# A change to a kernel

A Trainium2 kernel in raw Bass. Each change is traced through the code before it is run; then its result is given, and at the end why.

## The inputs

From the reference program:

~~~python
D_MODEL = 1024
BATCH = 1
SEQ = 256
DEPTH = 2
GRID_W = 64
CTX_LEN = 256
HEAD_DIM = 64
N_Q_HEADS = 8
N_KV_HEADS = 2
Q_PER_KV = N_Q_HEADS // N_KV_HEADS
D_ATTN = N_Q_HEADS * HEAD_DIM
D_KV = N_KV_HEADS * HEAD_DIM
WINDOW = 128
BLOCK = 128
ROPE_THETA = 10000.0
D_SSM = D_MODEL // 2
SSM_GROUP = 16
N_SSM_GROUPS = D_SSM // SSM_GROUP
SSM_STATE = 64
D_IN = D_ATTN + 2 * D_KV + D_SSM + 2 * D_MODEL
D_FF = 2816
N_EXPERTS = 8
TOP_K = 2
D_FF_EXPERT = 3584
N_DENSE = (DEPTH + 1) // 2
N_MOE = DEPTH // 2
RMS_EPS = 1e-6
NEG_INF = -1e30
kernel_name = 'hybrid_dit_window_gqa_s5_moe'
_drawn_inputs = setup_inputs
def setup_inputs(seed: int = 0) -> dict:
    key = jax.random.key(seed)
    ks = iter(jax.random.split(key, 40))
    f32 = jnp.float32
    def nrm(shape, s):
        return s * jax.random.normal(next(ks), shape, f32)
    D = D_MODEL
    G, P, H = N_SSM_GROUPS, SSM_STATE, SSM_GROUP
    n_idx = jnp.arange(P, dtype=f32)
    return {
        'x': nrm((BATCH, SEQ, D), 1.0),
        'c': nrm((BATCH, D), 1.0),
        'ctx': nrm((BATCH, CTX_LEN, D), 1.0),
        'c_ctx': nrm((D,), 1.0),
        'w_mod': nrm((DEPTH, D, 6 * D), 0.5 * D ** -0.5),
        'b_mod': nrm((DEPTH, 6 * D), 0.02),
        'norm_g': 1.0 + nrm((DEPTH, 4, D), 0.02),
        'w_in': nrm((DEPTH, D, D_IN), D ** -0.5),
        'attn_sink': nrm((DEPTH, N_Q_HEADS), 0.5),
        'ssm_a_re': -0.5 + nrm((DEPTH, 2, G, P), 0.01),
        'ssm_a_im': math.pi * n_idx + nrm((DEPTH, 2, G, P), 0.01),
        'ssm_log_dt': jax.random.uniform(next(ks), (DEPTH, 2, G), f32, math.log(1e-3), math.log(1e-1)),
        'ssm_b_re': nrm((DEPTH, 2, G, P, H), (2.0 * H) ** -0.5),
        'ssm_b_im': nrm((DEPTH, 2, G, P, H), (2.0 * H) ** -0.5),
        'ssm_c_re': nrm((DEPTH, 2, G, H, P), (2.0 * P) ** -0.5),
        'ssm_c_im': nrm((DEPTH, 2, G, H, P), (2.0 * P) ** -0.5),
        'ssm_d': nrm((DEPTH, D_SSM), 1.0),
        'w_glu': nrm((DEPTH, D_SSM, D_SSM), D_SSM ** -0.5),
        'b_glu': nrm((DEPTH, D_SSM), 0.02),
        'w_branch_attn': nrm((DEPTH, D_ATTN, D), D_ATTN ** -0.5),
        'w_branch_ssm': nrm((DEPTH, D_SSM, D), D_SSM ** -0.5),
        'w_out': nrm((DEPTH, D, D), D ** -0.5),
        'w_ffn_gate': nrm((N_DENSE, D, D_FF), D ** -0.5),
        'w_ffn_up': nrm((N_DENSE, D, D_FF), D ** -0.5),
        'w_ffn_down': nrm((N_DENSE, D_FF, D), D_FF ** -0.5),
        'w_router': nrm((N_MOE, D, N_EXPERTS), D ** -0.5),
        'b_router': nrm((N_MOE, N_EXPERTS), 0.01),
        'w_exp_gate': nrm((N_MOE, N_EXPERTS, D, D_FF_EXPERT), D ** -0.5),
        'w_exp_up': nrm((N_MOE, N_EXPERTS, D, D_FF_EXPERT), D ** -0.5),
        'w_exp_down': nrm((N_MOE, N_EXPERTS, D_FF_EXPERT, D), D_FF_EXPERT ** -0.5),
    }
def setup_inputs(seed=0):
    import zlib
    import numpy as np
    out = dict(_drawn_inputs(seed))
    spreads = {}
    factors = {'attn_sink': 8.0, 'ssm_a_re': 6.668, 'b_glu': 8.0, 'b_router': 4.232}
    for name, (base, spread) in spreads.items():
        noise = np.random.default_rng([zlib.crc32(name.encode()), seed]).standard_normal(out[name].shape)
        drawn = base * np.exp(spread * noise) if base else spread * noise
        out[name] = __import__('jax').numpy.asarray(drawn.astype(out[name].dtype))
    for name, factor in factors.items():
        out[name] = (out[name] * factor).astype(out[name].dtype)
    return out
~~~

## The kernel

This version passes the check below. Parts that the changes do not touch are left out, as marked.

~~~python
from contextlib import ExitStack
import numpy as np
import concourse.bass as bass
from concourse import mybir
F = mybir.dt.float32
R = mybir.dt.float32r
I32 = mybir.dt.int32
ACT = mybir.ActivationFunctionType
ALU = mybir.AluOpType
AX = mybir.AxisListType.X
P = 128
L = 2
D = 1024
KT = D // P
N = 512
TT = N // P
CTX = 256
# ... lines 18 to 22 left out
G = 32
H = 16
T = 8
# ... lines 26 to 29 left out
FC = 256
EPS = 1e-6
# ... lines 32 to 37 stand in the diff
INV_LN2 = 1.4426950408889634
def toks(l):
    return [0, 1, 2, 3] if l == 0 else [2, 3]
class Banks:
# ... lines 42 to 45 left out
    def begin(self, pe, key, bank, i=None, per=0):
        if self.uses[bank] > 0:
            pe.wait_ge(self.free[bank], self.uses[bank] if i is None else self.uses[bank] + i * per)
        self.uses[bank] += 1
        assert key not in self.emptied, key
        self.emptied[key] = (self.free[bank], self.uses[bank], per, bank)
    def end(self, ins, key, per=0):
        bank = self.emptied[key][3]
        self.fulls[bank] += 1
        ins.then_inc(self.full[bank], 1)
        self.filled[key] = (self.full[bank], self.fulls[bank], per)
    def end_unit(self, ins, key, unit, per=0):
        ins.then_inc(self.w_used, 1)
        self.filled[key] = (self.w_used, unit + 1, per)
    def wait(self, eng, key, i=None, turns_back=0):
        sem, count, per = self.filled[key]
        count -= turns_back * per
        eng.wait_ge(sem, count if i is None else count + i * per)
    def release(self, ins, key):
        ins.then_inc(self.emptied[key][0], 1)
    def released(self, eng, key, i=None, turns_back=0):
        sem, count, per, _ = self.emptied[key]
        count -= turns_back * per
        eng.wait_ge(sem, count if i is None else count + i * per)
# ... lines 70 to 81 left out
        for nb in range(12):
# ... lines 83 to 94 left out
        for nb in range(2):
            rows(("pa", l, nb), a["w_branch_attn"][l], 0, 4, nb * 512, 512)
            rows(("pb", l, nb), a["w_branch_ssm"][l], 0, 4, nb * 512, 512)
        for nb in range(2):
# ... lines 99 to 116 left out
EC = 512
# ... lines 118 to 129 left out
def build_program(nc, a, consts, out):
    units = weight_units(a)
    U = {u[0]: n for n, u in enumerate(units)}
# ... lines 133 to 137 left out
    with ctx:
# ... lines 139 to 143 left out
        def sb(name, shape, dt, at):
            return nc.alloc_sbuf_tensor_at(name, shape, dt, offset=at)
        r_raw, r_split = region(3 * 8192), region(3 * 16384)
        r_x, r_ht, r_ot = region(16384), region(32768), region(16384)
        r_gb, r_qk, r_qs = region(8192), region(12288), region(10240)
        r_uy, r_small, r_ring = region(8192), region(15104), region(10240)
# ... lines 150 to 152 left out
        X = sb("X", [P, TT, D], F, r_x)
        S = sb("ssm_state", [P, 2, G, C], F, r_x)
# ... lines 155 to 201 left out
        HTF = sb("HT_f32", [P, KT, CTX], F, r_uy)
        SIL = sb("silu", [P, 2, 512], F, r_uy)
        HF = sb("hidden_f", [P, 2, 512], F, r_uy + 4096)
        PW = sb("powers", [P, 2, T + 1, G], F, r_small)
        BB = sb("b_bar", [P, 2, G, H], F, r_small + 2304)
        CC = sb("c_mat", [P, 2, G, H], F, r_small + 2304 + 4096)
        A8 = sb("a_chunk", [P, 2, 2, G], F, r_small + 2304 + 8192)
        PG = sb("powers_in_out", [P, 2, 2, T, G], F, r_small + 11008)
        BT = sb("b_bar_tmp", [P, 2, 512], F, r_small + 11008)
        GP = sb("in_mats_pre", [P, 2, 4, P], F, r_qs + 4096)
        GT = sb("in_mats_t", [P, 2, 4, P], F, r_qs)
        DR = sb("ssm_skip", [H, G, H], F, r_qs + 8192)
        ZS = sb("zoh", [P, 16, G], F, r_ring + 8192)
        TM = sb("tmp", [P, 512], F, r_ring + 8192)
# ... lines 216 to 226 stand in the diff
            size = 4 * int(np.prod(shape[1:]))
            t = sb(name, shape, dt, cur[0])
            cur[0] += (size + 31) // 32 * 32
            return t
        CT = small("consts", [P, 768 + 128])
        EYE = CT[:, 0:128]
# ... lines 233 to 241 left out
        SS = small("sumsq", [P, TT])
# ... lines 243 to 245 left out
        DTR = small("ssm_dt", [P, G])
        ARI = small("ssm_a_rows", [G, 2, P])
        ZI = small("zoh_int", [P, G], I32)
# ... lines 249 to 259 left out
        banks_t = [ctx.enter_context(nc.psum_tensor(f"bank{i}", [P, 512], F)) for i in range(8)]
# ... lines 261 to 271 left out
        banks = Banks(full, free, w_used)
        dve_step, act_step, pool_step = sem("dve_step"), sem("act_step"), sem("pool_step")
# ... lines 274 to 276 left out
        ld_cols, ld_x, ld_gb, cols_ready = sem("ld_cols"), sem("ld_x"), sem("ld_gb"), sem("cols_ready")
        sq_done, ms_ready, rt_done = sem("sq_done"), sem("ms_ready"), sem("rt_done")
        xn_ready, ht_hi, ht_ready = sem("xn_ready"), sem("ht_hi"), sem("ht_ready")
# ... lines 280 to 285 left out
        ld_ssm, ld_skip, ang_ready, sin_done = sem("ld_ssm"), sem("ld_skip"), sem("ang_ready"), sem("sin_done")
        prep_done, gp_ready, v_fwd = sem("prep_done"), sem("in_pre"), sem("v_fwd")
# ... lines 288 to 292 left out
        y_zero, x_new, x_stored = sem("y_zero"), sem("x_new"), sem("x_stored")
# ... lines 294 to 299 left out
        LD_SSM = 14 * 16
        xn_ready_at = {(0, 0): 4, (0, 1): 8, (1, 0): 12, (1, 1): 14}
        ht_ready_at = {(0, 0): 8, (0, 1): 16, (1, 0): 24, (1, 1): 32}
        att_items = lambda l: [(t, h) for t in toks(l) for h in range(NH)]
        att_base = [0, 4 * NH]
        norm_no = {(0, 0): 0, (0, "r0"): 1, (0, 1): 2, (0, "r1"): 3, (1, 0): 4, (1, "r0"): 5, (1, 1): 6, (1, "r1"): 7}
        x_new_at = {(0, 0): 4, (0, 1): 8, (1, 0): 10, (1, 1): 12}
        ld_x_at = {(0, 0): 32, (0, 1): 64, (0, 2): 64, (1, 0): 64, (1, 1): 80, (1, 2): 80}
# ... lines 308 to 314 left out
        def _(pe):
            def unit(key):
                n = U[key]
# ... lines 318 to 320 left out
            def mm3(outp, lhs, rhs, start, stop):
                for j, (x, w) in enumerate(MM3):
                    ins = nc.tensor.matmul(outp, lhs(x, w), rhs(x, w), start=start and j == 0, stop=stop and j == 2)
# ... lines 324 to 329 stand in the diff
            banks.end(nc.tensor.transpose(bank(6)[:, 0:16], CV[:, :], EYE[0:16, 0:16]), "cond")
# ... lines 331 to 336 stand in the diff
                        if hf == 0:
                            banks.begin(pe, key, nb % 4)
# ... lines 339 to 341 left out
                        if hf == 1:
                            banks.end_unit(ins, key, U[("mod", l, nb, hf)])
# ... lines 344 to 349 left out
            def norm(l, n, tiles):
                pe.wait_ge(xn_ready, xn_ready_at[(l, n)])
                for k in range(KT):
                    key = ("norm", l, n, k)
                    b = 6 + k % 2
                    banks.begin(pe, key, b)
                    for t in tiles:
                        ins = nc.tensor.transpose(bank(b)[:, t * P:(t + 1) * P], YA[:, t, k * P:(k + 1) * P], EYE)
                    banks.end(ins, key)
# ... lines 359 to 377 left out
            def inproj(l):
                pe.wait_ge(ht_ready, ht_ready_at[(l, 0)])
# ... lines 380 to 413 left out
            def attention(l):
# ... lines 415 to 445 left out
                def pv(i):
# ... lines 447 to 458 left out
                    if h == NH - 1:
                        banks.end(ins, key)
                n = len(items)
                for i in range(n + 3):
                    if i < n:
                        scores(i)
                    if 2 <= i < n + 2:
# ... lines 466 to 482 stand in the diff
                    b = 6 + q % 2
                    s = q // 2
                    banks.begin(pe, ("uc", l, q), b)
                    for g in range(8):
                        gl = (8 * q + g) % 16
                        ins = nc.tensor.transpose(bank(b)[:, g * C:(g + 1) * C],
                                                  UP[s * C:(s + 1) * C, gl, :, :].rearrange("p t h -> p (t h)"),
                                                  EYE[s * C:(s + 1) * C, s * C:(s + 1) * C])
                    banks.end(ins, ("uc", l, q))
# ... lines 492 to 571 left out
            def merge(l):
# ... lines 573 to 592 left out
                for nb in range(2):
                    for hf in range(2):
                        w = unit(("out", l, nb, hf))
                        for t in toks(l):
                            key = ("out", l, nb, t)
                            if hf == 0:
                                banks.begin(pe, key, t)
# ... lines 600 to 602 left out
                            if hf == 1 and t == 3:
                                banks.end_unit(ins, key, U[("out", l, nb, hf)])
                            elif hf == 1:
                                banks.end(ins, key)
                            elif t == 3:
                                ins.then_inc(w_used, 1)
# ... lines 609 to 614 stand in the diff
                            b = (4 if kind == "g" else 6) + f
                            key = ("f" + kind, c, f)
                            banks.begin(pe, key, b)
# ... lines 618 to 620 left out
                            if f == 0:
                                banks.end(ins, key)
# ... lines 623 to 721 left out
            def router():
# ... lines 723 to 740 left out
                banks.end(ins, "rank")
                for nb in (1, 0):
                    banks.begin(pe, ("ye0", nb), nb, None, MOE_USES[nb])
                    ins = nc.tensor.matmul(bank(nb)[:, :], PUT[:, 0, :], YA[:, 2, nb * 512:(nb + 1) * 512],
                                           start=True, stop=True)
# ... lines 746 to 752 stand in the diff
                ssm_in(l)
# ... lines 754 to 758 left out
                norm(l, 1, toks(l))
                if l == 0:
                    pe.wait_ge(ht_ready, ht_ready_at[(l, 1)])
# ... lines 762 to 770 left out
        def _(act):
            chain = Chain(act, act_step)
            rounded = [0]
            def round_to(n, i=None, past=0):
                last = NU + past if i is None else EUNITS + 3
                while rounded[0] <= min(n, last - 1):
                    u = rounded[0]
                    full_u = u if i is None else NU + u
                    slot = full_u % 3
                    if i is None:
                        act.wait_ge(w_landed[slot], 16 * (u // 3 + 1))
                        if u >= 3:
                            act.wait_ge(w_used, u - 2)
                    else:
                        act.wait_ge(w_landed[slot], 16 * (full_u // 3 + 1) + i * (16 * EUNITS // 3))
                        act.wait_ge(w_used, full_u - 2 + i * EUNITS)
                    nc.scalar.activation(split[:, slot, 0, :], raw[:, slot, :], ACT.Copy).then_inc(w_round, 1)
                    rounded[0] += 1
            banks.wait(act, "cond")
            banks.release(nc.scalar.activation(CF[:, :], banks_t[6][:, 0:16], ACT.Silu), "cond")
            banks.released(act, "cond")
# ... lines 792 to 806 stand in the diff
                    nc.scalar.activation(HT[:, 0, k, c0:N], TN[:, k % 2, c0:N], ACT.Copy).then_inc(ht_hi, 1)
            def square_sums(l, n, src, tiles):
                for t in tiles:
                    y = src[:, t - 2 if (l, n) == (1, "r1") else t, :]
                    chain(nc.scalar.activation(JUNK[:, t % 2, :], y, ACT.Square, accum_out=SS[:, t:t + 1]))
                nc.scalar.nop().then_inc(sq_done, 1)
                act.wait_ge(ms_ready, norm_no[(l, n)] + 1)
                a0, a1 = tiles[0], tiles[-1] + 1
                nc.scalar.activation(RS[:, a0:a1], RS[:, a0:a1], ACT.Sqrt).then_inc(rt_done, 1)
            def store_x(l, n):
                tiles = toks(l)
                act.wait_ge(x_new, x_new_at[(l, n)])
                if (l, n) == (1, 1):
                    for t in (2, 3):
                        act.dma_start(out[0, (t - 2) * P:(t - 1) * P, :], X[:, t, :]).then_inc(out_stored, 16)
                    act.wait_ge(out_stored, 32)
                elif (l, n) == (0, 1):
# ... lines 824 to 834 stand in the diff
                    banks.wait(act, ("kv", l, t))
                    nc.scalar.activation(V[:, t, :], banks_t[t][:, P:2 * P], ACT.Copy).then_inc(v_ready, 1)
                round_to(U[("u", l, 1)] + 2)
                for t in range(4):
# ... lines 839 to 841 left out
                    elif l > 0:
# ... lines 843 to 981 left out
                norm(l, 1, toks(l))
                if l == 0:
                    norm_hi(l, 1, c0)
                def ffn():
# ... lines 986 to 991 stand in the diff
                                if c > 0:
                                    banks.released(act, ("fu", c - 1, f))
                                banks.release(nc.scalar.activation(SIL[:, f, :], banks_t[4 + f][:, :], ACT.Silu), ("fg", c, f))
                        elif kind == "u":
# ... lines 996 to 1000 left out
                    act.wait_ge(w_used, U[("d", DFF // FC - 1)] + 1)
# ... lines 1002 to 1059 left out
        def _(dve):
# ... lines 1061 to 1063 left out
            def split_to(n, i=None, past=0):
                last = NU + past if i is None else EUNITS + 3
                while split_n[0] <= min(n, last - 1):
# ... lines 1067 to 1070 left out
                    V_.tensor_tensor(split[:, slot, 1, :], raw[:, slot, :], split[:, slot, 0, :].bitcast(F),
                                     ALU.subtract).then_inc(w_split, 1)
                    split_n[0] += 1
            def lo(out_, src, hi, sem=None):
                ins = V_.tensor_tensor(out_, src, hi.bitcast(F), ALU.subtract)
                return ins.then_inc(sem, 1) if sem is not None else ins
            V_.memset(CW[:, :, :, :].bitcast(F), 0.0).then_inc(cond_zero, 1)
# ... lines 1078 to 1083 stand in the diff
                for nb in range(12):
                    m = 12 * l + nb
                    split_to(U[("mod", l, nb, 1)] + 2)
                    banks.wait(dve, ("mod", l, nb))
# ... lines 1088 to 1090 left out
                    banks.release(V_.tensor_tensor(st, banks_t[nb % 4][0:2, :], BM[:, l, nb * 512:(nb + 1) * 512], ALU.add),
                                  ("mod", l, nb))
                    if nb // 2 in (2, 5):
                        j = nb // 2 // 3
# ... lines 1095 to 1177 stand in the diff
                banks.released(dve, ("cols", l))
                for s in range(2):
# ... lines 1180 to 1183 left out
            def rstd(l, n, tiles):
                k = norm_no[(l, n)]
                a0, a1 = tiles[0], tiles[-1] + 1
                dve.wait_ge(sq_done, k + 1)
                V_.tensor_scalar(RS[:, a0:a1], SS[:, a0:a1], 1.0 / D, EPS, ALU.mult, ALU.add).then_inc(ms_ready, 1)
                dve.wait_ge(rt_done, k + 1)
                chain(V_.reciprocal(RS[:, a0:a1], RS[:, a0:a1]))
            def norm(l, n, tiles):
                rstd(l, n, tiles)
                for t in tiles:
                    V_.tensor_scalar(YA[:, t, :], X[:, t, :], RS[:, t:t + 1], None, ALU.mult).then_inc(xn_ready, 1)
                for k in range(KT):
                    key = ("norm", l, n, k)
                    b = banks_t[6 + k % 2]
                    banks.wait(dve, key)
                    kk = ht_ready_at[(l, n)] - 8 + k
                    if kk >= 2 and (l, n) != (1, 1):
                        dve.wait_ge(ht_ready, kk - 1)
                    dst = (lambda s: HTF[:, k, :]) if (l, n) == (1, 1) else (lambda s: TN[:, k % 2, s * CTX:(s + 1) * CTX])
                    for s in sorted({t // 2 for t in tiles}):
                        c = s * 32 + 16 * n + k
                        ins = V_.tensor_scalar(dst(s), b[:, s * CTX:(s + 1) * CTX], AF[:, s, n, k:k + 1],
                                               COLS[:, c:c + 1], ALU.mult, ALU.add)
                    banks.release(ins, key)
                    if (l, n) != (1, 1) and k > 0:
                        norm_lo(l, n, k - 1, tiles[0] * P)
                if (l, n) != (1, 1):
                    norm_lo(l, n, KT - 1, tiles[0] * P)
            def norm_lo(l, n, k, a0):
                banks.released(dve, ("norm", l, n, k))
                dve.wait_ge(ht_hi, ht_ready_at[(l, n)] - 8 + k + 1)
                lo(HT[:, 1, k, a0:N], TN[:, k % 2, a0:N], HT[:, 0, k, a0:N], ht_ready)
            def rope(src, dst, nh, t, key, done):
# ... lines 1217 to 1220 left out
                t0 = TM[:, 0:nh * 32].rearrange("p (a b c) -> p a b c", b=shape[2], c=32)
                t1 = TM[:, 256:256 + nh * 32].rearrange("p (a b c) -> p a b c", b=shape[2], c=32)
# ... lines 1223 to 1229 left out
                V_.tensor_tensor(dst(1), dst(1), t1, ALU.add).then_inc(done, 1)
# ... lines 1231 to 1328 left out
            def ssm_out(l):
                dve.wait_ge(ld_skip, 16 * (l + 1))
                chain(V_.tensor_tensor(DR[:, :, :], DR[:, :, :], EYE[0:H, 0:H].unsqueeze(1).broadcast_to([H, G, H]), ALU.mult))
                for q in range(9):
                    if q < 8:
# ... lines 1334 to 1344 left out
                        V_.tensor_tensor(o[1], o[1], tm, ALU.subtract).then_inc(h_ready, 1)
# ... lines 1346 to 1397 left out
            def residual(l, n):
                rstd(l, f"r{n}", toks(l))
                dve.wait_ge(ld_gb, 32 * (2 * l + n + 1))
                dve.wait_ge(ld_x, ld_x_at[(l, n + 1)])
                for t in toks(l):
                    y = YA[:, t - 2 if (l, n) == (1, 1) else t, :]
                    chain(V_.scalar_tensor_tensor(y, y, RS[:, t:t + 1], GB[:, t // 2, :], ALU.mult, ALU.mult))
                    V_.tensor_tensor(X[:, t, :], X[:, t, :], y, ALU.add).then_inc(x_new, 1)
                dve.wait_ge(x_new, x_new_at[(l, n)])
            def ffn():
# ... lines 1408 to 1413 stand in the diff
                            banks.wait(dve, ("fu", c, f))
                            if 2 * c + f >= 2:
                                dve.wait_ge(hc_ready, 2 * c + f - 1)
                            banks.release(V_.tensor_tensor(HF[:, f, :], banks_t[6 + f][:, :], SIL[:, f, :], ALU.mult),
# ... lines 1418 to 1421 left out
                    elif kind == "d":
# ... lines 1423 to 1434 left out
            def picks(dst, j, sem, gates=None):
# ... lines 1436 to 1529 left out
            def plan():
# ... lines 1531 to 1545 left out
                for k in range(MAXB - NE):
# ... lines 1547 to 1551 left out
                    for src, dst in rows:
                        chain(V_.tensor_tensor(OV[:, 3, :], OV[:, 2, :], src, ALU.mult))
                        chain(V_.tensor_reduce(dst, OV[:, 3, :], AX, ALU.add))
                    chain(V_.tensor_scalar(SLOT[:, :, b:b + 1], SLOT[:, :, b:b + 1], -float(P), None, ALU.add))
                chain(V_.memset(SLOT[:, :, MAXB:MAXB + 1], -1.0))
                chain(V_.memset(GB_[:, :, MAXB:MAXB + 1], 0.0))
# ... lines 1558 to 1564 stand in the diff
                ssm_in(l)
                split_to(U[("gate", l, 7)] + 2)
# ... lines 1567 to 1570 left out
                split_to(U[("out", l, 1, 1)] + 2)
                residual(l, 0)
                norm(l, 1, toks(l))
# ... lines 1574 to 1596 left out
                dve.nop().then_inc(ya_done, 1)
                residual(l, 1)
        @block.gpsimd
        def _(pool):
            pool.dma_start(CT[:, :], consts[:, 0:896]).then_inc(ld_const, 16)
            pool.dma_start(CV[8:16, :], a["c"].rearrange("b (k p) -> (b k) p", p=P)).then_inc(ld_cond, 16)
            pool.dma_start(CV[0:8, :], a["c_ctx"].rearrange("(k p) -> k p", p=P)).then_inc(ld_cond, 16)
            for s in range(2):
# ... lines 1605 to 1614 stand in the diff
                        pool.dma_start(BI[h, r, :, :], a[name][l, d].rearrange("g p h -> p g h")).then_inc(ld_ssm, 16)
# ... lines 1616 to 1628 stand in the diff
                    gates_seen = 0
                    for m in range(12 * L):
# ... lines 1631 to 1634 left out
                        else:
                            banks.released(pool, ("mod", ll, nb))
                        pool.dma_start(modrow[ll, :, nb * 512:(nb + 1) * 512], MS[:, m % 2, :]).then_inc(mod_stored[m % 2], 16)
                    for x in range(2):
                        pool.wait_ge(mod_stored[x], 16 * 6 * L)
# ... lines 1640 to 1645 left out
                pool.dma_start(SK[:, :], a["attn_sink"][l].partition_broadcast(P)).then_inc(ld_sink, 16)
                for x in range(2):
                    pool.wait_ge(u_stored[x], 32 * (l + 1))
                pool.wait_ge(prep_done, l + 1)
# ... lines 1650 to 1653 left out
                for s in range(2):
                    h = slice(64 * s, 64 * s + 64)
                    nc.gpsimd.tensor_copy(UP[h, :, :, :].rearrange("p g t h -> p t g h"),
                                          UU[h, :, :].rearrange("p t (g h) -> p t g h", g=H)).then_inc(u_grouped, 1)
# ... lines 1658 to 1667 left out
                for c in range(1, C - 1):
# ... lines 1669 to 1671 left out
                    nc.gpsimd.tensor_tensor(m0, A8[:, 0, :, :], state, ALU.mult).then_inc(pool_step, 1)
                    nc.gpsimd.tensor_tensor(m1, A8[:, 1, :, :], state[:, ::-1, :], ALU.mult).then_inc(pool_step, 1)
# ... lines 1674 to 1680 left out
                for half in range(l, 2):
                    low = S[64:P, :, :, 32 * half:32 * half + 16]
                    high = S[64:P, :, :, 32 * half + 16:32 * half + 32]
                    for dst, src in ((REV[64:P], low), (low, high[:, :, :, ::-1]), (high, REV[64:P][:, :, :, ::-1])):
                        nc.gpsimd.tensor_copy(dst, src).then_inc(pool_step, 1)
# ... lines 1686 to 1688 left out
                pool.nop().then_inc(rec_done, 1)
# ... lines 1690 to 1692 left out
                for ft in range(8):
                    if ft >= 2:
                        pool.wait_ge(m_f, 8 * l + ft - 1)
                    elif ft == 0:
# ... lines 1697 to 1699 left out
                for n_ in range(2):
                    if n_ == 0:
# ... lines 1702 to 1707 stand in the diff
                    if (l, n_) == (0, 0):
                        pool.dma_start(X[:, 0:2, :], a["ctx"][0].rearrange("(t p) d -> p t d", p=P)).then_inc(ld_x, 16)
                        pool.dma_start(X[:, 2:4, :], a["x"][0].rearrange("(t p) d -> p t d", p=P)).then_inc(ld_x, 16)
                    elif (l, n_) == (1, 0):
                        pool.dma_start(X[:, 2:4, :], xscr[CTX:N, :].rearrange("(t p) d -> p t d", p=P)).then_inc(ld_x, 16)
                    elif (l, n_) == (1, 1):
                        pool.dma_start(TAB[:, :, :], consts[:, 896:1152].rearrange("p (a b) -> p a b", a=2)).then_inc(ld_tab, 16)
        @block.sync
        def _(sp):
            loaded = [0]
            def load_to(n):
                while loaded[0] <= min(n, NU - 1):
# ... lines 1720 to 1722 left out
                    _, src, nk, ncol = units[u]
                    sp.dma_start(raw[:, u % 3, :].rearrange("p (a n) -> p a n", a=nk), src).then_inc(w_landed[u % 3], 16)
# ... lines 1725 to 1737 left out
            sp.dma_start(BR[:, :], a["b_router"][0].partition_broadcast(P)).then_inc(ld_wr, 16)
# ... lines 1739 to 1741 left out
            def load_unit(n, expert, i):
# ... lines 1743 to 1747 left out
                if kind == "d":
                    src = w[c * EC + h * 256:c * EC + (h + 1) * 256, :]
                else:
                    src = w[h * 512:(h + 1) * 512, c * EC:(c + 1) * EC]
                nk = 2 if kind == "d" else 4
                sp.dma_start(raw[:, slot, :].rearrange("p (a n) -> p a n", a=nk),
                             src.rearrange("(a p) n -> p a n", p=P)).then_inc(w_landed[slot], 16)
# ... lines 1755 to 1771 left out
    before = (np.arange(P)[:, None] < np.arange(P)[None, :]).astype(f)
# ... lines 1773 to 1796 left out
~~~

## The check

Each version is built for the chip and then run in the instruction-level simulator with its race detector on. The run must end, and the outputs must be finite and agree with the reference within bounds. A version can fail by a data race, a semaphore race, a deadlock, NaN or inf, wrong values, a read of memory that it has not written, or a refusal by the build. The simulator fills memory that was never written with NaN and refuses most reads of bytes that still belong to an earlier tile.

## Change 1, to the kernel above

~~~diff
--- before.py
+++ after.py
@@ -32,6 +32,9 @@
 NEG = -(2.0 ** 103)
 MM3 = ((0, 0), (0, 1), (1, 0))
 TWO_PI = 6.283185307179586
+PREP_PARTS = 13
+PREP_SIN = 5
+PREP0, PREP1 = 9, 6
 PI_PARTS = (6.28125, 0.0019353071693331003, 1.0253131677018246e-11)
 ROUND = 12582912.0
 LN2 = (0.693359375, -2.1219444005469057e-4)
@@ -216,11 +219,12 @@
         CW = sb("cond_cols", [P, 2, KT, P], R, r_ring)
         STG = sb("stage", [P, 2, 512], F, r_ring)
         JUNK = sb("junk", [P, 2, D], F, r_ring)
+        JUNK0 = sb("junk_first", [P, 2, D], F, r_gb)
         TN = sb("norm_tmp", [P, 2, 512], F, r_ring + 4096)
         SGT = sb("glu_sig", [P, 2, 512], F, r_ring)
         SF = sb("ssm_out_f", [P, 2, 512], F, r_ring + 4096)
-        CI = sb("c_rows", [P, 2, 4, 2, 64], F, r_uy)
-        BI = sb("b_rows", [P, 2, G, H], F, r_uy + 4096)
+        CI_ = [sb(f"c_rows{l}", [P, 2, 4, 2, 64], F, (r_uy, r_ring)[l]) for l in range(L)]
+        BI_ = [sb(f"b_rows{l}", [P, 2, G, H], F, (r_uy, r_ring)[l] + 4096) for l in range(L)]
         names = iter(range(10 ** 6))
         cur = [r_const]
         def small(name, shape, dt=F):
@@ -324,6 +328,17 @@
                 return ins
             def bank(i):
                 return banks_t[i]
+            def ssm_prep(l):
+                pe.wait_ge(ld_ssm, LD_SSM * (l + 1))
+                for r in range(2):
+                    banks.begin(pe, ("arow", l, r), 6 + r)
+                    banks.end(nc.tensor.transpose(bank(6 + r)[:, 0:G], ARI[:, r, :], EYE[0:G, 0:G]), ("arow", l, r))
+                for r in range(2):
+                    banks.begin(pe, ("crow", l, r), 4 + r)
+                    for b in range(4):
+                        ins = nc.tensor.transpose(bank(4 + r)[:, b * P:(b + 1) * P],
+                                                  CI_[l][:, r, b, :, :].rearrange("p a b -> p (a b)"), EYE)
+                    banks.end(ins, ("crow", l, r))
             pe.wait_ge(ld_const, 16)
             pe.wait_ge(ld_cond, 32)
             banks.begin(pe, "cond", 6)
@@ -331,6 +346,8 @@
             pe.wait_ge(cond_ready, 1)
             for l in range(L):
                 for nb in range(12):
+                    if (l, nb) == (0, PREP0 - 1):
+                        ssm_prep(0)
                     key = ("mod", l, nb)
                     for hf in range(2):
                         w = unit(("mod", l, nb, hf))
@@ -466,17 +483,6 @@
                         turn(i - 2)
                     if i >= 3:
                         pv(i - 3)
-            def ssm_prep(l):
-                pe.wait_ge(ld_ssm, LD_SSM * (l + 1))
-                for r in range(2):
-                    banks.begin(pe, ("arow", l, r), 6 + r)
-                    banks.end(nc.tensor.transpose(bank(6 + r)[:, 0:G], ARI[:, r, :], EYE[0:G, 0:G]), ("arow", l, r))
-                for r in range(2):
-                    banks.begin(pe, ("crow", l, r), 4 + r)
-                    for b in range(4):
-                        ins = nc.tensor.transpose(bank(4 + r)[:, b * P:(b + 1) * P],
-                                                  CI[:, r, b, :, :].rearrange("p a b -> p (a b)"), EYE)
-                    banks.end(ins, ("crow", l, r))
             def ssm_in(l):
                 pe.wait_ge(u_grouped, 2 * (l + 1))
                 for q in range(4):
@@ -609,6 +615,8 @@
             def ffn():
                 base = U[("g", 0)]
                 for n, (kind, c) in enumerate(ffn_order(DFF // FC)):
+                    if n == PREP1:
+                        ssm_prep(1)
                     w = unit((kind, c))
                     if kind in "gu":
                         for f in range(2):
@@ -746,7 +754,6 @@
                 banks.end(ins, ("ye0", 0), MOE_FULLS[0])
                 gather("ga0")
             for l in range(L):
-                ssm_prep(l)
                 columns(l)
                 norm(l, 0, range(4))
                 inproj(l)
@@ -792,15 +799,27 @@
             act.wait_ge(cond_zero, 1)
             nc.scalar.activation(CW[:, 0, :, 0:2], CF[:, :].rearrange("p (s k) -> p k s", s=2), ACT.Copy)\
                 .then_inc(cond_hi, 1)
-            round_to(U[("mod", L - 1, 11, 1)] + 2)
+            def sines(l):
+                act.wait_ge(ang_ready, l + 1)
+                nc.scalar.activation(ZS[:, 7, :], ZS[:, 6, :], ACT.Sin)
+                nc.scalar.activation(ZS[:, 8, :], ZS[:, 6, :], ACT.Sin, scale=0.5).then_inc(sin_done, 1)
+            def squares(tiles, junk):
+                for t in tiles:
+                    chain(nc.scalar.activation(junk[:, t % 2, :], X[:, t, :], ACT.Square, accum_out=SS[:, t:t + 1]))
+                nc.scalar.nop().then_inc(sq_done, 1)
             def norm(l, n, tiles):
-                for t in tiles:
-                    chain(nc.scalar.activation(JUNK[:, t % 2, :], X[:, t, :], ACT.Square, accum_out=SS[:, t:t + 1]))
-                k = norm_no[(l, n)]
-                nc.scalar.nop().then_inc(sq_done, 1)
-                act.wait_ge(ms_ready, k + 1)
+                if (l, n) != (0, 0):
+                    squares(tiles, JUNK)
+                act.wait_ge(ms_ready, norm_no[(l, n)] + 1)
                 a0, a1 = tiles[0], tiles[-1] + 1
                 nc.scalar.activation(RS[:, a0:a1], RS[:, a0:a1], ACT.Sqrt).then_inc(rt_done, 1)
+            for m in range(12 * L):
+                round_to(U[("mod", m // 12, m % 12, 1)] + 2)
+                if m == PREP0 + PREP_SIN:
+                    sines(0)
+                elif m == PREP0:
+                    act.wait_ge(ld_x, ld_x_at[(0, 0)])
+                    squares(range(4), JUNK0)
             def norm_hi(l, n, c0):
                 for k in range(KT):
                     banks.released(act, ("norm", l, n, k))
@@ -824,11 +843,8 @@
                     act.dma_start(xscr.rearrange("(t p) d -> p t d", p=P), X[:, :, :]).then_inc(x_stored, 16)
             for l in range(L):
                 c0 = 0 if l == 0 else CTX
-                act.wait_ge(ang_ready, l + 1)
-                nc.scalar.activation(ZS[:, 7, :], ZS[:, 6, :], ACT.Sin)
-                nc.scalar.activation(ZS[:, 8, :], ZS[:, 6, :], ACT.Sin, scale=0.5).then_inc(sin_done, 1)
                 act.wait_ge(ld_x, ld_x_at[(l, 0)])
-                norm(l, 0, list(range(4)))
+                norm(l, 0, range(4))
                 norm_hi(l, 0, 0)
                 round_to(U[("kv", l)] + 2)
                 for t in range(4):
@@ -986,6 +1002,8 @@
                     base = U[("g", 0)]
                     for n, (kind, c) in enumerate(ffn_order(DFF // FC)):
                         round_to(base + n + 2)
+                        if n == PREP1 + PREP_SIN:
+                            sines(1)
                         if kind == "g":
                             for f in range(2):
                                 banks.wait(act, ("fg", c, f))
@@ -1078,6 +1096,98 @@
             dve.wait_ge(cond_zero, 1)
             dve.wait_ge(cond_hi, 1)
             lo(CW[:, 1, :, 0:2], CF[:, :].rearrange("p (s k) -> p k s", s=2), CW[:, 0, :, 0:2], cond_ready)
+            def Z(k):
+                return ZS[:, k, :]
+            def cmul(ore, oim, ar, ai, br, bi, t0, t1):
+                chain(V_.tensor_tensor(t0, ai, bi, ALU.mult))
+                chain(V_.tensor_tensor(ore, ar, br, ALU.mult))
+                chain(V_.tensor_tensor(t1, ai, br, ALU.mult))
+                chain(V_.tensor_tensor(oim, ar, bi, ALU.mult))
+                chain(V_.tensor_tensor(ore, ore, t0, ALU.subtract))
+                chain(V_.tensor_tensor(oim, oim, t1, ALU.add))
+            def exact_exp(dst, src, stage):
+                if stage == 0:
+                    chain(V_.tensor_scalar(Z(11), src, -87.0, 88.0, ALU.max, ALU.min))
+                    chain(V_.tensor_scalar(Z(12), Z(11), INV_LN2, ROUND, ALU.mult, ALU.add))
+                    chain(V_.tensor_scalar(Z(12), Z(12), -ROUND, None, ALU.add))
+                    for part in LN2:
+                        chain(V_.scalar_tensor_tensor(Z(11), Z(12), -part, Z(11), ALU.mult, ALU.add))
+                    chain(V_.tensor_scalar(Z(13), Z(11), 1.0 / 7, 1.0, ALU.mult, ALU.add))
+                else:
+                    for j in range(6, 0, -1):
+                        chain(V_.scalar_tensor_tensor(Z(13), Z(13), 1.0 / j, Z(11), ALU.mult, ALU.mult))
+                        chain(V_.tensor_scalar(Z(13), Z(13), 1.0, None, ALU.add))
+                    chain(V_.tensor_scalar(ZI[:, :], Z(12), 127.0, 8388608.0, ALU.add, ALU.mult))
+                    chain(V_.tensor_tensor(dst, Z(13), ZI[:, :].bitcast(F), ALU.mult))
+            def ssm_prep(l, part):
+                BI = BI_[l]
+                if part == 0:
+                    dve.wait_ge(ld_ssm, LD_SSM * (l + 1))
+                    for r in range(2):
+                        banks.wait(dve, ("arow", l, r))
+                        banks.release(V_.tensor_copy(Z(r), banks_t[6 + r][:, 0:G]), ("arow", l, r))
+                        banks.released(dve, ("arow", l, r))
+                    for r in range(2):
+                        banks.wait(dve, ("crow", l, r))
+                        ins = V_.tensor_scalar(CC[:, r, :, :].rearrange("p a b -> p (a b)"), banks_t[4 + r][:, :],
+                                               1.0 if r == 0 else -1.0, None, ALU.mult)
+                        banks.release(ins, ("crow", l, r))
+                        banks.released(dve, ("crow", l, r))
+                elif part == 1:
+                    exact_exp(Z(2), DTR[:, :], 0)
+                elif part == 2:
+                    exact_exp(Z(2), DTR[:, :], 1)
+                elif part == 3:
+                    chain(V_.tensor_tensor(Z(3), Z(0), Z(2), ALU.mult))
+                    exact_exp(Z(4), Z(3), 0)
+                elif part == 4:
+                    exact_exp(Z(4), Z(3), 1)
+                elif part == 5:
+                    chain(V_.tensor_tensor(Z(5), Z(1), Z(2), ALU.mult))
+                    chain(V_.tensor_scalar(Z(10), Z(5), 1.0 / TWO_PI, ROUND, ALU.mult, ALU.add))
+                    chain(V_.tensor_scalar(Z(10), Z(10), -ROUND, None, ALU.add))
+                    chain(V_.tensor_copy(Z(6), Z(5)))
+                    for piece in PI_PARTS:
+                        chain(V_.scalar_tensor_tensor(Z(6), Z(10), -piece, Z(6), ALU.mult, ALU.add))
+                    V_.tensor_scalar(Z(6), Z(6), 3.1415925, -3.1415925, ALU.min, ALU.max).then_inc(ang_ready, 1)
+                elif part == 6:
+                    dve.wait_ge(sin_done, l + 1)
+                    chain(V_.tensor_tensor(Z(9), Z(8), Z(8), ALU.mult))
+                    chain(V_.tensor_scalar(Z(9), Z(9), -2.0, 1.0, ALU.mult, ALU.add))
+                    chain(V_.memset(PW[:, 0, 0, :], 1.0))
+                    chain(V_.memset(PW[:, 1, 0, :], 0.0))
+                    chain(V_.tensor_tensor(PW[:, 0, 1, :], Z(4), Z(9), ALU.mult))
+                    chain(V_.tensor_tensor(PW[:, 1, 1, :], Z(4), Z(7), ALU.mult))
+                    chain(V_.tensor_tensor(Z(10), Z(0), Z(0), ALU.mult))
+                    chain(V_.tensor_tensor(Z(11), Z(1), Z(1), ALU.mult))
+                    chain(V_.tensor_tensor(Z(10), Z(10), Z(11), ALU.add))
+                    chain(V_.reciprocal(Z(10), Z(10)))
+                elif part == 7:
+                    chain(V_.tensor_scalar(Z(11), PW[:, 0, 1, :], -1.0, None, ALU.add))
+                    chain(V_.tensor_scalar(Z(12), Z(1), -1.0, None, ALU.mult))
+                    cmul(Z(13), Z(14), Z(11), PW[:, 1, 1, :], Z(0), Z(12), Z(3), Z(5))
+                    chain(V_.tensor_tensor(Z(13), Z(13), Z(10), ALU.mult))
+                    chain(V_.tensor_tensor(Z(14), Z(14), Z(10), ALU.mult))
+                elif part == 8:
+                    wide = lambda z: z.unsqueeze(2).broadcast_to([P, G, H])
+                    t0, t1 = (BT[:, r, :].rearrange("p (g h) -> p g h", g=G) for r in range(2))
+                    cmul(BB[:, 0, :, :], BB[:, 1, :, :], wide(Z(13)), wide(Z(14)), BI[:, 0, :, :], BI[:, 1, :, :], t0, t1)
+                elif part < 12:
+                    n = k = 2 ** (part - 9)
+                    b = lambda r: PW[:, r, k:k + 1, :].broadcast_to([P, n, G])
+                    tmp = [BT[:, r, 0:n * G].rearrange("p (t g) -> p t g", t=n) for r in range(2)]
+                    cmul(PW[:, 0, k + 1:k + n + 1, :], PW[:, 1, k + 1:k + n + 1, :], PW[:, 0, 1:n + 1, :],
+                         PW[:, 1, 1:n + 1, :], b(0), b(1), *tmp)
+                else:
+                    f, w = slice(0, 64), slice(64, P)
+                    for r in range(2):
+                        chain(V_.tensor_copy(PG[f, 0, r, :, :], PW[f, r, 7::-1, :]))
+                        chain(V_.tensor_copy(PG[w, 0, r, :, :], PW[w, r, 0:8, :]))
+                        chain(V_.tensor_copy(PG[f, 1, r, :, :], PW[f, r, 1:9, :]))
+                        chain(V_.tensor_copy(PG[w, 1, r, :, :], PW[w, r, 8:0:-1, :]))
+                        chain(V_.tensor_copy(A8[:, 0, r, :], PW[:, 0, 8, :]))
+                    chain(V_.tensor_scalar(A8[:, 1, 0, :], PW[:, 1, 8, :], -1.0, None, ALU.mult))
+                    V_.tensor_copy(A8[:, 1, 1, :], PW[:, 1, 8, :]).then_inc(prep_done, 1)
             dve.wait_ge(ld_const, 16)
             dve.wait_ge(ld_bm, 64)
             for l in range(L):
@@ -1095,83 +1205,8 @@
                         banks.released(dve, ("mod", l, nb))
                         V_.tensor_tensor(st, st, NG[:, l, j, (nb % 2) * 512:(nb % 2 + 1) * 512], ALU.mult)\
                             .then_inc(mod_row, 1)
-            def Z(k):
-                return ZS[:, k, :]
-            def exact_exp(dst, src):
-                chain(V_.tensor_scalar(Z(11), src, -87.0, 88.0, ALU.max, ALU.min))
-                chain(V_.tensor_scalar(Z(12), Z(11), INV_LN2, ROUND, ALU.mult, ALU.add))
-                chain(V_.tensor_scalar(Z(12), Z(12), -ROUND, None, ALU.add))
-                for part in LN2:
-                    chain(V_.scalar_tensor_tensor(Z(11), Z(12), -part, Z(11), ALU.mult, ALU.add))
-                chain(V_.tensor_scalar(Z(13), Z(11), 1.0 / 7, 1.0, ALU.mult, ALU.add))
-                for j in range(6, 0, -1):
-                    chain(V_.scalar_tensor_tensor(Z(13), Z(13), 1.0 / j, Z(11), ALU.mult, ALU.mult))
-                    chain(V_.tensor_scalar(Z(13), Z(13), 1.0, None, ALU.add))
-                chain(V_.tensor_scalar(ZI[:, :], Z(12), 127.0, 8388608.0, ALU.add, ALU.mult))
-                chain(V_.tensor_tensor(dst, Z(13), ZI[:, :].bitcast(F), ALU.mult))
-            def cmul(ore, oim, ar, ai, br, bi, t0, t1):
-                chain(V_.tensor_tensor(t0, ai, bi, ALU.mult))
-                chain(V_.tensor_tensor(ore, ar, br, ALU.mult))
-                chain(V_.tensor_tensor(t1, ai, br, ALU.mult))
-                chain(V_.tensor_tensor(oim, ar, bi, ALU.mult))
-                chain(V_.tensor_tensor(ore, ore, t0, ALU.subtract))
-                chain(V_.tensor_tensor(oim, oim, t1, ALU.add))
-            def ssm_prep(l):
-                dve.wait_ge(ld_ssm, LD_SSM * (l + 1))
-                for r in range(2):
-                    banks.wait(dve, ("arow", l, r))
-                    banks.release(V_.tensor_copy(Z(r), banks_t[6 + r][:, 0:G]), ("arow", l, r))
-                    banks.released(dve, ("arow", l, r))
-                for r in range(2):
-                    banks.wait(dve, ("crow", l, r))
-                    ins = V_.tensor_scalar(CC[:, r, :, :].rearrange("p a b -> p (a b)"), banks_t[4 + r][:, :],
-                                           1.0 if r == 0 else -1.0, None, ALU.mult)
-                    banks.release(ins, ("crow", l, r))
-                    banks.released(dve, ("crow", l, r))
-                exact_exp(Z(2), DTR[:, :])
-                chain(V_.tensor_tensor(Z(3), Z(0), Z(2), ALU.mult))
-                exact_exp(Z(4), Z(3))
-                chain(V_.tensor_tensor(Z(5), Z(1), Z(2), ALU.mult))
-                chain(V_.tensor_scalar(Z(10), Z(5), 1.0 / TWO_PI, ROUND, ALU.mult, ALU.add))
-                chain(V_.tensor_scalar(Z(10), Z(10), -ROUND, None, ALU.add))
-                chain(V_.tensor_copy(Z(6), Z(5)))
-                for part in PI_PARTS:
-                    chain(V_.scalar_tensor_tensor(Z(6), Z(10), -part, Z(6), ALU.mult, ALU.add))
-                V_.tensor_scalar(Z(6), Z(6), 3.1415925, -3.1415925, ALU.min, ALU.max).then_inc(ang_ready, 1)
-                dve.wait_ge(sin_done, l + 1)
-                chain(V_.tensor_tensor(Z(9), Z(8), Z(8), ALU.mult))
-                chain(V_.tensor_scalar(Z(9), Z(9), -2.0, 1.0, ALU.mult, ALU.add))
-                chain(V_.memset(PW[:, 0, 0, :], 1.0))
-                chain(V_.memset(PW[:, 1, 0, :], 0.0))
-                chain(V_.tensor_tensor(PW[:, 0, 1, :], Z(4), Z(9), ALU.mult))
-                chain(V_.tensor_tensor(PW[:, 1, 1, :], Z(4), Z(7), ALU.mult))
-                chain(V_.tensor_tensor(Z(10), Z(0), Z(0), ALU.mult))
-                chain(V_.tensor_tensor(Z(11), Z(1), Z(1), ALU.mult))
-                chain(V_.tensor_tensor(Z(10), Z(10), Z(11), ALU.add))
-                chain(V_.reciprocal(Z(10), Z(10)))
-                chain(V_.tensor_scalar(Z(11), PW[:, 0, 1, :], -1.0, None, ALU.add))
-                chain(V_.tensor_scalar(Z(12), Z(1), -1.0, None, ALU.mult))
-                cmul(Z(13), Z(14), Z(11), PW[:, 1, 1, :], Z(0), Z(12), Z(3), Z(5))
-                chain(V_.tensor_tensor(Z(13), Z(13), Z(10), ALU.mult))
-                chain(V_.tensor_tensor(Z(14), Z(14), Z(10), ALU.mult))
-                wide = lambda z: z.unsqueeze(2).broadcast_to([P, G, H])
-                t0, t1 = (BT[:, r, :].rearrange("p (g h) -> p g h", g=G) for r in range(2))
-                cmul(BB[:, 0, :, :], BB[:, 1, :, :], wide(Z(13)), wide(Z(14)), BI[:, 0, :, :], BI[:, 1, :, :], t0, t1)
-                for k in (1, 2, 4):
-                    n = k
-                    b = lambda r: PW[:, r, k:k + 1, :].broadcast_to([P, n, G])
-                    tmp = [BT[:, r, 0:n * G].rearrange("p (t g) -> p t g", t=n) for r in range(2)]
-                    cmul(PW[:, 0, k + 1:k + n + 1, :], PW[:, 1, k + 1:k + n + 1, :], PW[:, 0, 1:n + 1, :],
-                         PW[:, 1, 1:n + 1, :], b(0), b(1), *tmp)
-                f, w = slice(0, 64), slice(64, P)
-                for r in range(2):
-                    chain(V_.tensor_copy(PG[f, 0, r, :, :], PW[f, r, 7::-1, :]))
-                    chain(V_.tensor_copy(PG[w, 0, r, :, :], PW[w, r, 0:8, :]))
-                    chain(V_.tensor_copy(PG[f, 1, r, :, :], PW[f, r, 1:9, :]))
-                    chain(V_.tensor_copy(PG[w, 1, r, :, :], PW[w, r, 8:0:-1, :]))
-                    chain(V_.tensor_copy(A8[:, 0, r, :], PW[:, 0, 8, :]))
-                chain(V_.tensor_scalar(A8[:, 1, 0, :], PW[:, 1, 8, :], -1.0, None, ALU.mult))
-                V_.tensor_copy(A8[:, 1, 1, :], PW[:, 1, 8, :]).then_inc(prep_done, 1)
+                    if 0 <= m - PREP0 < PREP_PARTS:
+                        ssm_prep(0, m - PREP0)
             def columns(l):
                 banks.wait(dve, ("cols", l))
                 banks.release(V_.tensor_copy(COLS[:, :], banks_t[7][:, 0:100]), ("cols", l))
@@ -1408,6 +1443,8 @@
                 base = U[("g", 0)]
                 for n, (kind, c) in enumerate(ffn_order(DFF // FC)):
                     split_to(base + n + 2)
+                    if 0 <= n - PREP1 < PREP_PARTS:
+                        ssm_prep(1, n - PREP1)
                     if kind == "u":
                         for f in range(2):
                             banks.released(dve, ("fg", c, f))
@@ -1558,7 +1595,6 @@
                 chain(V_.tensor_scalar(PLAN[:, 1 + MAXB:16], PLAN[:, 1:5], 0.0, None, ALU.mult))
                 V_.tensor_copy(PLANI[:, :], PLAN[:, :]).then_inc(plan_ready, 1)
             for l in range(L):
-                ssm_prep(l)
                 columns(l)
                 norm(l, 0, list(range(4)))
                 inproj(l)
@@ -1605,10 +1641,10 @@
                 pool.dma_start(BM[s:s + 1, :, :], a["b_mod"].unsqueeze(0)).then_inc(ld_bm, 16)
                 pool.dma_start(NG[s:s + 1, :, :, :], a["norm_g"][:, 1::2, :].unsqueeze(0)).then_inc(ld_bm, 16)
             def ssm_loads(l):
-                if l > 0:
-                    pool.wait_ge(x_new, x_new_at[(0, 1)])
+                CI, BI = CI_[l], BI_[l]
                 for d in range(2):
                     h = slice(64 * d, 64 * d + 64)
+                    pool.dma_start(DTR[h, :], a["ssm_log_dt"][l, d].partition_broadcast(64)).then_inc(ld_ssm, 16)
                     for r, name in enumerate(("ssm_a_re", "ssm_a_im")):
                         pool.dma_start(ARI[:, r, h], a[name][l, d]).then_inc(ld_ssm, 16)
                     for r, name in enumerate(("ssm_b_re", "ssm_b_im")):
@@ -1616,13 +1652,10 @@
                     for r, name in enumerate(("ssm_c_re", "ssm_c_im")):
                         pool.dma_start(CI[:, r, :, d, :], a[name][l, d].rearrange("(b g) h p -> (g h) b p", g=8))\
                             .then_inc(ld_ssm, 16)
+            ssm_loads(0)
             for l in range(L):
-                for d in range(2):
-                    if l > 0 and d == 0:
-                        pool.wait_ge(x_new, x_new_at[(0, 1)])
-                    pool.dma_start(DTR[64 * d:64 * d + 64, :], a["ssm_log_dt"][l, d].partition_broadcast(64))\
-                        .then_inc(ld_ssm, 16)
-                ssm_loads(l)
+                if l > 0:
+                    pool.wait_ge(x_new, x_new_at[(0, 1)])
                 if l == 0:
                     pool.dma_start(X[:, 0:2, :], a["ctx"][0].rearrange("(t p) d -> p t d", p=P)).then_inc(ld_x, 16)
                     pool.dma_start(X[:, 2:4, :], a["x"][0].rearrange("(t p) d -> p t d", p=P)).then_inc(ld_x, 16)
@@ -1702,6 +1735,9 @@
                         pool.wait_ge(m_ready, 8 * (l + 1))
                     else:
                         pool.wait_ge(x_new, x_new_at[(l, 0)])
+                        if l == 0:
+                            pool.wait_ge(ht_ready, ht_ready_at[(0, 1)])
+                            ssm_loads(1)
                     for s in range(2):
                         pool.dma_start(GB[:, s, :], modrow[l, s, (3 * n_ + 2) * D:(3 * n_ + 3) * D].partition_broadcast(P))\
                             .then_inc(ld_gb, 16)
~~~

### Trace

1. Hunks in order.
 - Constants: `PREP_PARTS = 13`, `PREP_SIN = 5`, `PREP0, PREP1 = 9, 6`.
 - Buffers: `JUNK0` at `r_gb`. `CI_`/`BI_` are one per layer: layer 0 at `r_uy`, layer 1 at `r_ring`.
 - PE: `ssm_prep` moves up, called before mod 8 and before ffn unit 6; banks 4 to 7, `ld_ssm`.
 - ACT: `sines`, `squares`, a stepwise `round_to` loop, and `sines(1)` at ffn n = 11; `ang_ready`, `sin_done`, `sq_done`, `SS`.
 - DVE: `ssm_prep` in 13 parts, at m = 9..21 and n = 6..18; `ZS`, `PW`, `BB`, `CC`, `PG`, `A8`, `BT`, `prep_done`.
 - Pool: `ssm_loads(0)` at the start, `ssm_loads(1)` after `ht_ready`; the DTR loads are folded in.

2. Is the load count right? Per direction: DTR 1, a 2, b 2, c 2, which is 7. Two directions give 14, so 224 per layer, equal to `LD_SSM`. Layer 1's increments start only after `ht_ready` 16, long past both layer-0 waits on 224. The count is unambiguous.

3. Do the 13 parts equal the old body? Part 0 covers evacuations; 1 and 2 exp of DTR; 3 and 4 exp of Z(3); 5 angles; 6 and 7 the step; 8 `BB`; 9, 10, 11 give k = 1, 2, 4; 12 `PG` and `A8`. Between exp stages only Z(11), Z(12), Z(13) are carried. Part 7 uses Z(3), Z(5) as scratch after their last readers. `BT` shares bytes with `PG`; part 12 writes `PG` after part 11, through `chain`. The arithmetic is the old one.

4. Mod-loop progress. Before mod 8, PE waits `ld_ssm` 224, which Pool issues with no wait on PE. `banks.begin` on bank 6 waits for the "cond" release, already given by ACT; banks 7, 4, 5 have no earlier use in the printed code. DVE part 0 runs at m = 9, after it evacuates mod 9; the mod banks are 0..3, so no cycle. At m = 14 ACT rounds to U(mod 14, 1) + 2, whose wait `w_used >= u - 2` needs only mod 14's first half consumed. It then waits `ang_ready` 1. DVE part 5 follows the mod 14 evacuation, needing only units already rounded. At m = 15 DVE may wait for ACT rounding, but ACT has its angles by then. Part 6 at m = 15 waits `sin_done` 1. The last part, m = 21, is below 24. It advances.

5. Early squares: at m = 9 ACT waits `ld_x` 32, the first two X loads of layer 0. Pool issues them after `ssm_loads(0)`, before the mod stores, so nothing circular arises. `SS` is then read by DVE's `rstd` after `sq_done` 1, the same number as before since `norm` skips (0, 0). `range(4)` supports `tiles[0]` and `tiles[-1]`.

6. What lies at `r_gb` at m = 9? `JUNK0` is 2·1024·4 = 8192 bytes, exactly the region. GB's first load comes after layer-0 stages that depend on `norm(0, 0)`, hence after `sq_done`. `BM` (2·6144·4 = 49152 bytes) and `NG` (16384) are live in the mod loop, and their placement is in left-out lines. `NG` over `r_gb` would be clobbered; over `r_qk` and `r_qs` it would not. The printed lines do not decide this. Using the ring's `JUNK` would have hit `CW`, so the separate buffer is consistent with a checked layout.

7. Do the layer-0 parts hit `CW`? `CW` spans ring bytes 0..8191, `ZS` 8192..10239: disjoint. `CI_[0]`, `BI_[0]` keep `r_uy`, loaded at the start as before. Parts write `r_small` during the mod loop: PW 2304, BB and CC 4096 each, A8 512, PG 4096, ending at 15104, the region's size. NG cannot be wholly inside it and extending past it would reach `CW`, so the live mod operands are unlikely there.

8. Layer-1 loads into the ring. `CI_[1]` covers ring 0..4095, `BI_[1]` 4096..8191. Earlier users are `CW`, `JUNK`, `TN`, `STG`, `SGT`, `SF`. The loads follow `pool.wait_ge(x_new, 4)` and `pool.wait_ge(ht_ready, 16)`. The sixteenth `ht_ready` is the last `norm_lo` of (0, 1), the last reader of `TN`; it also waited `ht_hi`, so ACT's reads are complete. The `JUNK` squares ended before `sq_done`. Layer-0 `ARI` and `DTR` readers ended in the mod phase. The old wait on `x_new` 8 is no longer needed for these bytes, since they left `r_uy`, where `SIL` and `HF` live during the ffn.

9. Later overwriters: the squares of (0, "r1") write `JUNK` after the ffn. PE reads `CI_[1]` before unit 6, and DVE reads `BI_[1]` at n = 14. ACT waits `w_used` through the last d unit, which needs hidden values DVE produced after part 8. That closes the overlap.

10. ffn progress. DFF/FC = 11 chunks, 33 units; part 12 falls at n = 18. At n = 6 PE begins banks 6, 7, 4, 5. Their previous uses are released by DVE and ACT at indices below 6, which both handle before prep. `split_to(base + 8)` needs units through base + 5 used, and PE uses those before its prep. DVE part 0 then releases the transposes ahead of its own work at n = 6. At n = 11 ACT rounds to base + 13, needing unit 10 consumed, then waits `ang_ready` 2; DVE gets there through `split_to(base + 13)`, already rounded. No cycle. `free` waits stay serial, since each `begin` waits for the preceding release; bank totals before the router are unchanged.

11. Does layer-1 prep overwrite live layer-0 tables? `A8` is read by Pool's recurrence, ended by `rec_done`, before merge and the ffn. `PG`, `CC` serve `ssm_in` and `ssm_out`, earlier too. `ZS` shares bytes with `TM`, which appears in `rope` only among printed lines, and rope of layer 1 comes after n = 18. Whether an ffn buffer is placed over `r_small` is in left-out lines.

12. Does Pool's new wait stall anything? Only the GB load for (0, 1) follows, needed by `residual(0, 1)` after the ffn. `norm(0, 1)` needs nothing from it. The pool continues.

13. Weighing: no printed line yields a fault. The riskiest new access is the set of loads into the ring for layer 1, closed by `pool.wait_ge(ht_ready, ht_ready_at[(0, 1)])`. Residual doubt rests on hidden aliases of `r_gb` in the mod loop and `r_small` in the ffn. The former would give a race or a refused read. The forecast is a pass.

Verdict before the run: it passes the check (chance of passing: 77 in 100).

### Result

The version passed the check.

## Why change 1 passed

A near version failed with a data race:

~~~text
RaceCondition: Single-core race (core 0)
WRITE(junk_116) without proper synchronization with prior op READ(cond_cols_114) which is PE instruction #577, but this WRITE is only synchronized with PE instructions through #575.
Prior Instruction I-799 :  PE Matmult out=[dt.float32@bank3_set:[[512, 128], [1, 512]]] in=[dt.float32r@split_50_set+10240:[[12288, 128], [1, 512]], dt.float32r@cond_cols_114_set+512:[[2048, 128], [1, 128]]] start_tensor_calc=False stop_tensor_calc=False tile_size=(128, 128) tile_position=(0, 0) 
[cut]
~~~

From that version to this one:

~~~diff
--- before.py
+++ after.py
@@ -220,4 +220,5 @@
         STG = sb("stage", [P, 2, 512], F, r_ring)
         JUNK = sb("junk", [P, 2, D], F, r_ring)
+        JUNK0 = sb("junk_first", [P, 2, D], F, r_gb)
         TN = sb("norm_tmp", [P, 2, 512], F, r_ring + 4096)
         SGT = sb("glu_sig", [P, 2, 512], F, r_ring)
@@ -803,16 +804,21 @@
                 nc.scalar.activation(ZS[:, 7, :], ZS[:, 6, :], ACT.Sin)
                 nc.scalar.activation(ZS[:, 8, :], ZS[:, 6, :], ACT.Sin, scale=0.5).then_inc(sin_done, 1)
+            def squares(tiles, junk):
+                for t in tiles:
+                    chain(nc.scalar.activation(junk[:, t % 2, :], X[:, t, :], ACT.Square, accum_out=SS[:, t:t + 1]))
+                nc.scalar.nop().then_inc(sq_done, 1)
+            def norm(l, n, tiles):
+                if (l, n) != (0, 0):
+                    squares(tiles, JUNK)
+                act.wait_ge(ms_ready, norm_no[(l, n)] + 1)
+                a0, a1 = tiles[0], tiles[-1] + 1
+                nc.scalar.activation(RS[:, a0:a1], RS[:, a0:a1], ACT.Sqrt).then_inc(rt_done, 1)
             for m in range(12 * L):
                 round_to(U[("mod", m // 12, m % 12, 1)] + 2)
                 if m == PREP0 + PREP_SIN:
                     sines(0)
-            def norm(l, n, tiles):
-                for t in tiles:
-                    chain(nc.scalar.activation(JUNK[:, t % 2, :], X[:, t, :], ACT.Square, accum_out=SS[:, t:t + 1]))
-                k = norm_no[(l, n)]
-                nc.scalar.nop().then_inc(sq_done, 1)
-                act.wait_ge(ms_ready, k + 1)
-                a0, a1 = tiles[0], tiles[-1] + 1
-                nc.scalar.activation(RS[:, a0:a1], RS[:, a0:a1], ACT.Sqrt).then_inc(rt_done, 1)
+                elif m == PREP0:
+                    act.wait_ge(ld_x, ld_x_at[(0, 0)])
+                    squares(range(4), JUNK0)
             def norm_hi(l, n, c0):
                 for k in range(KT):
@@ -839,5 +845,5 @@
                 c0 = 0 if l == 0 else CTX
                 act.wait_ge(ld_x, ld_x_at[(l, 0)])
-                norm(l, 0, list(range(4)))
+                norm(l, 0, range(4))
                 norm_hi(l, 0, 0)
                 round_to(U[("kv", l)] + 2)
~~~

The easiest place to break is the first set of square sums. `JUNK` and `CW` both start at `r_ring`, and `JUNK`'s 8192 bytes cover all of `CW`, which the PE reads in every mod matmul.

Before the change, ACT waited `ang_ready` after its mod rounding. DVE raised it only after evacuating all 24 mod results, so every `CW` read was over before `JUNK` was written. Moving the sines to m = 14 removes that protection.

The last rounding wait, `act.wait_ge(w_used, u - 2)` with u = U(last mod half) + 2, covers only the units before that half. The near version wrote `JUNK` behind that wait. Its message names WRITE `junk_116` against a read of `cond_cols_114` by PE instruction #577, with ordering only through #575.

The passing version calls `squares(range(4), JUNK0)`, with `JUNK0` at `r_gb`, and `if (l, n) != (0, 0)` keeps `norm` from writing `JUNK` for that norm. The later `JUNK` writes follow stages that need the mod results. The overlap comes from the code; the rule that an unordered write over bytes that another engine reads fails comes from the stated check and the message.

For layer 1, the ring loads follow `pool.wait_ge(ht_ready, ht_ready_at[(0, 1)])`, value 16, after the last `TN` reader.

On a chip. No chip run of this version is shown, and a pass in the simulator leaves that open.

The trace in hindsight. The forecast was right. Step 6 decided it: the ring's `JUNK` would have hit `CW`. It did not name the lost `ang_ready` ordering.

Step 12 is false: "Only the GB load for (0, 1) follows". `ssm_loads(1)` follows the wait too, with 14 loads taking `ld_ssm` to 448, and so does the layer 1 loop. No cycle results, since `ht_ready` 16 comes from `norm(0, 1)`, before the ffn.

Steps 6, 7 and 11 rested on left-out placement: the neighbours of `r_gb`, `NG`, and ffn buffers over `r_small`. Step 7's claim about reaching `CW` guessed the region order. Step 10 relied on the unprinted `ffn_order`. The pass settles these doubts for the simulator.

To carry over. When a wait moves earlier into a loop to overlap work, list every later write on that engine that it also ordered, and check aliased buffers such as `JUNK` over `CW` against the last reader.
